# A change to a kernel

A Trainium2 kernel in Tile. Each change is traced through the code before it is run; then its result is given, and at the end why.

## The inputs

From the reference program:

~~~python
D_MODEL = 1024
BATCH = 1
SEQ = 256
DEPTH = 2
POOL_WINDOWS = (2, 4, 8, 16)
POOL_GROUP = 64
POOL_WIDTH = POOL_GROUP * len(POOL_WINDOWS)
ATTN_HEADS = 4
ATTN_HEAD_DIM = 64
ATTN_WIDTH = ATTN_HEADS * ATTN_HEAD_DIM
IDX_HEADS = 8
IDX_DIM = 64
TOPK_MAX = 256
Q_BLOCK = 128
HGRN_HEADS = 4
HGRN_EXPAND = 128
HGRN_HEAD_V = 128
HGRN_KW = HGRN_HEADS * HGRN_EXPAND
HGRN_VW = HGRN_HEADS * HGRN_HEAD_V
HGRN_CHUNK = 64
KEY_MAX = 1.0 - 1e-6
REL_BUCKETS = 32
REL_MAX_DIST = 128
D_FF = 2816
N_SUB = 3
DN_ALPHA = (2 * DEPTH) ** 0.25
DN_BETA = (8 * DEPTH) ** -0.25
LN_EPS = 1e-5
RMS_EPS = 1e-6
MIX_WIDTH = POOL_WIDTH + ATTN_WIDTH + HGRN_VW
MIX_IN_WIDTHS = (POOL_WIDTH, ATTN_WIDTH, ATTN_WIDTH, ATTN_WIDTH, IDX_HEADS * IDX_DIM, IDX_DIM, IDX_HEADS,
                 HGRN_KW, HGRN_KW, HGRN_VW, HGRN_VW, 3 * D_MODEL)
MIX_IN_WIDTH = sum(MIX_IN_WIDTHS)
MIX_SPLITS = tuple(int(s) for s in np.cumsum(MIX_IN_WIDTHS)[:-1])
GRID_W = 64
CTX_LEN = 256
N_ODD = DEPTH // 2
def setup_inputs(seed=0):
    out = dict(first_inputs(seed))
    for name, value in second_inputs(seed + 1).items():
        if name != "x":
            out[name + "_2"] = value
    return out
def setup_inputs(seed=0):
    import zlib
    import numpy as np
    out = dict(_drawn_inputs(seed))
    spreads = {}
    factors = {'b_ada': 4.404,
     'pool_scale': 8.0,
     'hgrn_lb': 8.0,
     'hgrn_norm_g': 8.0,
     'norm_ffn_g_2': 3.151,
     'ffn_conv_b_2': 7.749,
     'gla_ab_2': 8.0,
     'ml_conv_b_2': 8.0,
     'gla_norm_g_2': 7.296,
     'ml_norm_g_2': 4.635,
     'ssd_conv_b_2': 7.152,
     'ssd_d_2': 8.0,
     'ssd_norm_g_2': 3.626}
    for name, (base, spread) in spreads.items():
        noise = np.random.default_rng([zlib.crc32(name.encode()), seed]).standard_normal(out[name].shape)
        drawn = base * np.exp(spread * noise) if base else spread * noise
        out[name] = jnp.asarray(drawn.astype(out[name].dtype))
    for name, factor in factors.items():
        out[name] = (out[name] * factor).astype(out[name].dtype)
    return out
~~~

## The kernel

This version passes the check below. Parts that the changes do not touch are left out, as marked.

~~~python
import math
from contextlib import ExitStack
from itertools import chain, cycle, islice
import numpy as np
import concourse.bass as bass
import concourse.tile as tile
from concourse import mybir
from concourse._compat import with_exitstack
F32 = mybir.dt.float32
F32R = mybir.dt.float32r
U8 = mybir.dt.uint8
AF = mybir.ActivationFunctionType
OP = mybir.AluOpType
AX = mybir.AxisListType
T = 256
D = 1024
KT = 8
DFF = 2816
FT = DFF // 128
ALPHA = 4.0 ** 0.25
LEVELS = (2, 4, 8, 16, 32, 64, 128)
NEG = -3.0e38
# ... lines 23 to 29 stand in the diff
EVEN_OFF = dict(gq=0, gk=256, gv=512, gg=1024, mq=1536, mk=2048, mv=2560, mo=3072, mg=3584)
MIX_OFF = dict(a=0, q=256, k=512, v=768, qi=1024, ki=1536, wi=1600, hq=1608, hf=2120, hi=2632, hg=3144, gates=3656)
def _consts():
    u = np.arange(128)[:, None]
    t = np.arange(128)[None, :]
    f = lambda m: m.astype(np.float32)
    parts = dict(
        ident=f(u == t), flip=f(u + t == 127), off4=0.25 * f(u != t),
        cap=np.where(u >= t, 3.4e38, NEG).astype(np.float32),
        mneg_b=np.where(u >= t, 0.0, -BIG).astype(np.float32),
    )
    levf, levb, mf, mb = [], [], [], []
    for L in LEVELS:
        mt = (t // L) * L + L // 2
        right = t >= mt
        levf.append(f(np.where(right, (u >= mt) & (u <= t), (u > t) & (u < mt))))
        levb.append(f(np.where(right, (u >= mt) & (u < t), (u >= t) & (u < mt))))
        same = (u // L) == (t // L)
        s_left = u < (u // L) * L + L // 2
        tr = np.nonzero(right[0])[0]
        tl = np.nonzero(~right[0])[0]
# ... lines 51 to 53 left out
    masks = np.concatenate(mf + mb, axis=1)
    small = np.concatenate(list(parts.values()), axis=1)
    offs = {k: i * 128 for i, k in enumerate(parts)}
    both = dict(ones=np.ones((128, 128), np.float32), cf=f(u <= t), sf=f(u > t), cb=f(u >= t), sb=f(u < t))
    lev = np.concatenate(levf + levb + list(both.values()), axis=1)
    boffs = {k: 1792 + i * 128 for i, k in enumerate(both)}
    pool = []
    for w in WINDOWS:
        s, tt = u, t
        band0 = ((s <= tt) & (s > tt - w)) / np.minimum(tt + 1, w) - (s == tt)
# ... lines 64 to 66 left out
    pool = np.concatenate(pool, axis=1)
    dist = np.maximum(np.arange(384) - 127, 0)
    d32 = np.maximum(dist, 1).astype(np.float32)
    large = 16 + (np.log(d32 / np.float32(16)) / np.float32(np.log(8.0)) * np.float32(16)).astype(np.int32)
    bucket = np.where(dist < 16, dist, np.minimum(large, 31))
    onehot = f(np.arange(32)[:, None] == bucket[None, :])
    onehot = np.ascontiguousarray(onehot[:, ::-1])
    return small, offs, boffs, lev, masks, pool, onehot
_SMALL, _OFF, _BOFF, _LEV, _MASK, _POOL, _OH = _consts()
_CONSTS = {"c_small": _SMALL, "c_lev": _LEV, "c_mask": _MASK, "c_pool": _POOL, "c_oh": _OH}
_COLV = (
    ("c", 8), ("c_2", 8), ("c_ctx_2", 8), ("b_ada", 144), ("ln_g", 48), ("ln_b", 48), ("mod_b_2", 96),
# ... lines 79 to 95 left out
class _K:
    def __init__(self, ctx, tc, I, out, dbg=None):
        self.ctx, self.tc, self.nc, self.I, self.out, self.dbg = ctx, tc, tc.nc, I, out, dbg or {}
        en = ctx.enter_context
        self.cp = en(tc.tile_pool(name="consts", bufs=1))
        self.wraw = en(tc.tile_pool(name="wraw", bufs=3))
        self.wsp = en(tc.tile_pool(name="wsplit", bufs=3))
        self.st = en(tc.tile_pool(name="stream", bufs=1))
        self.pp = en(tc.tile_pool(name="psum", bufs=2, space=bass.MemoryType.PSUM))
        self.dram = en(tc.tile_pool(name="scratch", bufs=1, space=bass.MemoryType.DRAM))
# ... lines 106 to 113 stand in the diff
    def fill(self, units):
        self.credit += units
        while self.credit >= self.pace:
            self.credit -= self.pace
            next(self.filler, None)
    def run(self, gen):
        for _ in gen:
            pass
    def weave(self, *gens):
        gens = [[g, n, 0] for g, n in gens]
        while gens:
            x = min(gens, key=lambda x: (x[2] + 0.5) / x[1])
            x[2] += 1
            try:
                next(x[0])
# ... lines 129 to 132 left out
    def mm(self, out, lhsT, rhs, start=True, stop=True):
        self.nc.tensor.matmul(out, lhsT, rhs, start=start, stop=stop)
    def ps(self, shape, tag="mm"):
        return self.pp.tile(shape, F32, tag=tag, name=tag, bufs=dict(mm=2, acc=3, aux=2, gv=1)[tag])
    def tt(self, out, a, b, op, eng=None):
        (eng or self.nc.vector).tensor_tensor(out=out, in0=a, in1=b, op=op)
    def mul(self, out, a, b, eng=None):
        self.tt(out, a, b, OP.mult, eng)
    def add(self, out, a, b, eng=None):
        self.tt(out, a, b, OP.add, eng)
    def sub(self, out, a, b, eng=None):
        self.tt(out, a, b, OP.subtract, eng)
    def stt(self, out, a, s, b, op0, op1, **kw):
        self.nc.vector.scalar_tensor_tensor(out, a, s, b, op0=op0, op1=op1, **kw)
    def ts(self, out, a, s1, s2=None, op0=OP.mult, op1=OP.bypass, eng=None):
        if s2 is None:
            (eng or self.nc.vector).tensor_scalar(out, a, s1, None, op0=op0)
        else:
            (eng or self.nc.vector).tensor_scalar(out, a, s1, s2, op0=op0, op1=op1)
    def act(self, out, a, f=AF.Copy, **kw):
        self.nc.scalar.activation(out, a, f, **kw)
    def silu2(self, out, p, th):
        self.act(th, p, AF.Tanh, scale=0.5)
        self.stt(out, th, 1.0, p, OP.add, OP.mult)
# ... lines 157 to 159 left out
    def col(self, name, i, n=1):
        o = _COLO[name] + i
        return self.colv[:, o:o + n]
    def c(self, name):
        if name in _BOFF:
            return self.wr(name).bitcast(F32)
        o = _OFF[name]
        return self.small[:, o:o + 128]
    def wr(self, name):
# ... lines 169 to 175 stand in the diff
    def tmp(self, shape, tag="tof"):
        return self.st.tile(shape, F32, tag=tag, name=tag, bufs=2)
    def setup(self):
        nc, I, cp = self.nc, self.I, self.cp
        self.small = cp.tile([128, _SMALL.shape[1]], F32, name="small")
        self.ones1 = cp.tile([128, 1], F32, name="ones1")
        nc.vector.memset(self.ones1, 1.0)
        self.ident = self.c("ident")
# ... lines 184 to 186 left out
        self.cond = cp.tile([128, 24], F32, name="cond")
        with self.tc.tile_pool(name="start", bufs=4) as self.sup:
            self.mods = {(l, j): [cp.tile([128, 8], F32, name=f"m{q}{l}{j}") for q in "AB"] for l in range(2) for j in range(3)}
            self.gates = {k: self.dram.tile([1, D], F32, name=f"gate{k[0]}{k[1]}") for k in self.mods}
            loads = self.start_loads()
            next(loads)
            raw = self.sup.tile([128, 1, 128], F32, tag="vraw", name="vraw", bufs=1)
            self.vectors(0, 1, raw, [nc.scalar, nc.sync],
                         lambda: nc.scalar.dma_start(self.small[:, :128], I["c_small"][:, :128]))
# ... lines 196 to 201 stand in the diff
        nb = -(-_NCOL // 128)
        raw = pool.tile([128, 16, 128], F32, tag="big", name="vraw", bufs=1)
        self.vectors(1, nb, raw, [nc.scalar])
        nc.sync.dma_start(self.small[:, 128:], I["c_small"][:, 128:])
        for n, k in (("hgrn_norm_g", 8), ("gla_norm_g_2", 4)):
            self.ts(self.col(n, 0, k), self.col(n, 0, k), 0.5)
        self.lev = cp.tile([128, _LEV.shape[1]], F32R, name="levr")
        self.mask = cp.tile([128, _MASK.shape[1]], U8, name="mask")
        for dst, src in ((self.lev, I["c_lev"]), (self.mask, I["c_mask"])):
# ... lines 211 to 224 stand in the diff
        yield from second
    def vectors(self, b0, b1, raw, engs, loads=None):
        nc = self.nc
        for name, size in _COLV:
            src, o, r = self.I[name], _COLO[name], 0
            while r < size:
                b, q = divmod(o + r, 128)
                n = min(128 - q, size - r)
                m = (size - r) // 128 if n == 128 and b0 <= b else 1
                if b0 <= b < b1:
                    s = bass.AP(tensor=src.tensor, offset=src.offset + r * 128, ap=[[128, n], [128 * 128, m], [1, 128]])
                    engs[0].dma_start(raw[q:q + n, b - b0:b - b0 + m], s)
                    engs = engs[1:] + engs[:1]
                r += n * m
        if loads is not None:
            loads()
        for b in range(b0, b1, 4):
            p = self.ps([128, 512], "aux")
            n = min(512, _NCOL - b * 128, (b1 - b) * 128)
            for o in range(0, n, 128):
# ... lines 245 to 275 stand in the diff
        for h in range(2):
            for c in (1, 0):
                c0 = c * D + h * 512
                for k0 in range(0, KT, 4):
                    raw = self.sup.tile([128, 4, 512], F32, tag="sraw", name="sraw", bufs=8)
                    self.nc.sync.dma_start(raw, w[k0 * 128:(k0 + 4) * 128, c0:c0 + 512].rearrange("(a p) n -> p a n", p=128))
                    self.start += [(h, c, k0 + i, raw[:, i]) for i in range(4)]
                    yield
        self.x = self.st.tile([128, 2, D], F32, tag="r", name="r", bufs=1)
        self.nc.sync.dma_start(self.x, self.by_t(self.I["x"][0]))
    def start_mod(self, A, B):
        p = self.ps([128, 2, 8], "acc")
        for i, (h, c, k, raw) in enumerate(self.start):
            s = self.cond[:, k:k + 1]
            o = lambda j: p[:, c, h * 4 + j:h * 4 + j + 1]
            if k == 4:
                for j in range(4):
                    self.mm(o(j), raw[:, j * 128:(j + 1) * 128], s, i + j == 4, False)
            elif k == 0:
                acc = self.sup.tile([128, 512], F32, tag="sacc", name="sacc", bufs=4)
                self.act(acc, raw, AF.Copy, scale=s)
            else:
                self.stt(acc, raw, s, acc, OP.mult, OP.add)
            if k == KT - 1:
                for j in range(4):
                    self.mm(o(j), acc[:, j * 128:(j + 1) * 128], self.ones1, False, i == len(self.start) - 1 and j == 3)
        for c, out, plus in ((1, A, 1.0), (0, B, 0.0)):
# ... lines 303 to 329 stand in the diff
        r = raw[:, :a * n].rearrange("p (a n) -> p a n", a=a)
        if prep is not None:
            prep(r)
        else:
            self.nc.sync.dma_start(r, src)
        return r
# ... lines 336 to 352 left out
    def kcols(self, w, c0, n):
        return w[:, c0:c0 + n].rearrange("(k p) n -> p k n", p=128)
    def prod_T(self, p, W, hT, ks=range(KT)):
        for k in ks:
            self.mm3(p, (W[0][:, k], W[1][:, k]), (hT.h[:, k], hT.l[:, k]), k == ks[0], k == ks[-1])
    def dense_T(self, hT, w, c0, n, evac, prep=None):
        for b in range(0, n, 256):
            m = min(256, n - b)
            r = self.load(self.kcols(w, c0 + b, m) if prep is None else None, (KT, m), prep)
# ... lines 362 to 368 left out
    def dense_rows(self, hT, w, c0, n, evac, prep=None):
        for b in range(0, n, 256):
            m = min(256, n - b)
            r = self.load(self.kcols(w, c0 + b, m) if prep is None else None, (KT, m), prep)
            ps = [self.ps([128, 256]) for _ in range(2)]
            for k0 in (0, 4):
                W = self.wsplit(r[:, k0:k0 + 4])
                for t in range(2):
                    s = slice(t * 128, t * 128 + 128)
                    for k in range(4):
                        kk = k0 + k
                        self.mm3(ps[t][:, :m], (hT.h[:, kk, s], hT.l[:, kk, s]), (W[0][:, k], W[1][:, k]),
                                 kk == 0, kk == KT - 1)
# ... lines 382 to 385 left out
    def dense_out(self, stat, nk, w, evac, nt=2, both=False, tag="acc"):
# ... lines 387 to 389 left out
        tags = iter((tag, tag, "acc", "gv") * 2)
        acc = {}
        for kb, h in steps:
            m = next((b for b in kbs if b > kb), nk) - kb
            if kb == 0:
                for t in range(nt):
                    acc[h, t] = self.ps([128, 512], next(tags))
                if nt == 2 and not both:
                    tags = iter((tag, tag))
# ... lines 399 to 401 left out
            for a, t in [(a, t) for t in range(nt) for a in range(m)] if last else [(a, t) for a in range(m) for t in range(nt)]:
                k = kb + a
                G = stat(k)
                s = slice(t * 128, t * 128 + 128)
# ... lines 406 to 412 left out
    def to_T(self, n, A, B, hT, full=None):
        for k0 in range(0, KT, 2):
            p = self.ps([128, 2, T], "aux")
            f = p if full is None else full[:, k0:k0 + 2]
            for t in range(2):
                for k in (0, 1):
                    self.nc.tensor.transpose(p[:, k, t * 128:(t + 1) * 128],
                                             n[:, t, (k0 + k) * 128:(k0 + k + 1) * 128], self.ident)
            for k in (0, 1):
                a, b = A[:, k0 + k:k0 + k + 1], B[:, k0 + k:k0 + k + 1]
                if k:
                    self.ts(f[:, k], p[:, k], a, b, OP.mult, OP.add)
                else:
                    self.act(f[:, k], p[:, k], AF.Identity, scale=a, bias=b)
            self.split(hT.h[:, k0:k0 + 2], hT.l[:, k0:k0 + 2], f)
        return hT
    def rstd(self, out, var, eps):
        n = var.shape[-1]
        self.ts(out, var, eps, None, op0=OP.add)
# ... lines 432 to 434 left out
    def ffn(self, hT, w_in, w_out, post, tail, more):
        with self.tc.tile_pool(name="ffn", bufs=1) as fp:
            G = fp.tile([128, FT, T], F32R, name="gh")
            L = fp.tile([128, FT, T], F32R, name="gl")
            for j in range(0, FT, 2):
                rg = self.load(self.kcols(w_in, j * 128, 256), (KT, 256))
                ru = self.load(self.kcols(w_in, DFF + j * 128, 256), (KT, 256))
                more(fp, j)
                for i in range(2):
                    p = self.ps([128, 2, T])
                    m = slice(i * 128, i * 128 + 128)
                    for q, r in enumerate((rg, ru)):
# ... lines 447 to 455 left out
    def affine(self, i, r, alpha):
        both = lambda a: a[:, None, :].to_broadcast([128, 2, 512])
        for h in range(2):
            s = slice(h * 512, h * 512 + 512)
            gb = self.st.tile([128, 2, 512], F32, tag="G", name="lngb", bufs=1)
            for j, v in enumerate(("ln_g", "ln_b")):
                src = self.I[v][i // 3, i % 3, s]
                self.nc.sync.dma_start(gb[:, j], bass.AP(tensor=src.tensor, offset=src.offset, ap=[[0, 128], [1, 512]]))
            self.stt(r[:, :, s], r[:, :, s], alpha, both(gb[:, 0]), OP.mult, OP.mult)
            yield
            self.stt(r[:, :, s], both(gb[:, 1]), alpha, r[:, :, s], OP.mult, OP.add)
            yield
    def residual(self, i, r):
        if i:
            yield from self.affine(i - 1, r, ALPHA)
        else:
            for t in range(2):
                self.ts(r[:, t], r[:, t], ALPHA)
            yield
    def post_ln(self, r, Grow):
        stats = self.st.tile([128, 2, 2, 6], F32, tag="stats", name="stats", bufs=2)
        G = self.rows(self.st, Grow, D, "G")
        def evac(h, t, acc):
            s = slice(h * 512, h * 512 + 512)
# ... lines 480 to 482 left out
        def finish():
            mv = self.st.tile([128, 2, 4], F32, tag="mv", name="mv", bufs=2)
            for t in range(2):
                self.nc.vector.bn_aggr(mv[:, t, 0:2], stats[:, t])
                self.rstd(mv[:, t, 2:3], mv[:, t, 1:2], 1e-5)
                self.stt(mv[:, t, 3:4], mv[:, t, 0:1], -1.0, mv[:, t, 2:3], OP.mult, OP.mult)
                s = slice(0, 512)
                self.act(r[:, t, s], r[:, t, s], AF.Identity, scale=mv[:, t, 2:3], bias=mv[:, t, 3:4])
                s = slice(512, D)
                self.ts(r[:, t, s], r[:, t, s], mv[:, t, 2:3], mv[:, t, 3:4], OP.mult, OP.add)
# ... lines 493 to 516 stand in the diff
        l, j = divmod(i, 3)
        self.lo_pool = LO_POOL[i]
        self.pace = PACE[i]
        rest = self.residual(i, self.cur)
        st = {}
        def post():
# ... lines 523 to 528 stand in the diff
            st["f"]()
            if nxt:
                self.operand(i + 1)
            for part in PARKED[i] if i < len(PARKED) else ():
                self.run(self.park(part, pool))
        def more(pool, step):
            if step in (8, 10, 12, 14):
                next(rest, None)
# ... lines 537 to 548 left out
        if j == 1:
            self.mixer(l, hT, post, tail, more)
        else:
            self.ffn(hT, I["ffn_w_in"][l, j // 2], I["ffn_w_out"][l, j // 2], post, tail, more)
    def mix_setup(self):
        nc, I = self.nc, self.I
# ... lines 555 to 559 left out
        p = self.ps([128, 512], "aux")
# ... lines 561 to 563 left out
        self.relrow = d = self.dram.tile([4, 384], F32, name="relrow")
        nc.sync.dma_start(d, row[:4, :384])
    def bias_setup(self):
        nc, d = self.nc, self.relrow
        hank = self.st.tile([128, 4, T], F32, tag="G", name="hank", bufs=1)
        nc.sync.dma_start(hank, bass.AP(tensor=d.tensor, offset=d.offset + 1, ap=[[1, 128], [384, 4], [1, T]]))
        for h in range(2):
            p = self.ps([128, 512], "aux")
            self.mm(p, self.c("flip"), hank[:, 2 * h:2 * h + 2].rearrange("p a b -> p (a b)"))
            self.act(self.relb[:, 2 * h:2 * h + 2].rearrange("p a b -> p (a b)"), p)
    def lower_bound(self):
        nc, I = self.nc, self.I
        e = self.st.tile([128, 2, 512], F32, tag="G", name="lbe", bufs=1)
        src = I["hgrn_lb"]
        nc.sync.dma_start(e, bass.AP(tensor=src.tensor, offset=src.offset, ap=[[0, 128], [512, 2], [1, 512]]))
# ... lines 579 to 587 left out
        self.ts(self.omlb, m, -1.0, 1.0, OP.mult, OP.add)
    def mixer(self, l, hT, post, tail, more):
        I = self.I
        w = I["mix_w_in"][l]
        sgd = self.dram.tile([128, 24, T], F32, name=f"sg{l}")
        with self.tc.tile_pool(name="mix", bufs=1) as mp:
            YH = mp.tile([128, KT, T], F32R, name="yh")
            YL = mp.tile([128, KT, T], F32R, name="yl")
            with self.tc.tile_pool(name="mixin", bufs=1) as hp:
# ... lines 597 to 603 left out
            with self.tc.tile_pool(name="merge", bufs=1) as gp:
                self.merge(l, gp, YH, YL, sgd, post, more)
                tail(gp)
    def mixer_rest(self, l, h, hT, w, hp, YH, YL, sgd):
        h["sil"] = sil = hp.tile([128, 2, 512], F32, tag="key", name="hsil", bufs=1)
        yield from self.dense_rows(hT, w, MIX_OFF["hg"], 512,
                                   lambda b, m, t, p: self.silu2(sil[:, t, b:b + m], p, self.tmp([128, T], "g")))
        yield from self.pool_mix(l, hT, w, hp, YH, YL)
        def ev(i, p):
            if i % 2 == 0:
                self.sgt = hp.tile([128, 2, T], F32, tag="sgt", name="sgt", bufs=1)
            self.act(self.sgt[:, i % 2], p, AF.Tanh, scale=0.5)
# ... lines 616 to 619 left out
        I = self.I
# ... lines 621 to 634 left out
                p2 = self.ps([128, T], "aux")
# ... lines 636 to 678 left out
            p = self.ps([128, 2, 2, 2, 64], "acc")
# ... lines 680 to 691 left out
                p = self.ps([128, 2, 128], "acc")
# ... lines 693 to 710 left out
        self.act(v, v, AF.Ln, scale=-1.0, bias=1.0)
# ... lines 712 to 718 left out
            p = self.ps([128, 2, T], "aux")
# ... lines 720 to 723 left out
        return dict(gh=gh, gl=gl, qT=qT, v=v, kT=kT)
# ... lines 725 to 737 left out
                    p = self.ps([128, 512], "acc")
# ... lines 739 to 760 left out
            p = self.ps([128, 128], "acc")
            self.mm(p, Z[:, 0, 7], Z[:, 1, 7])
            self.act(S[:, 2], p)
            po = self.ps([128, 2, 128], "acc")
# ... lines 765 to 772 left out
    def head_norm(self, p, mult, eps=1e-6):
# ... lines 774 to 790 left out
    def attention_in(self, hT, w, ap):
# ... lines 792 to 794 left out
        wT = self.tmp([128, T], "silu")
# ... lines 796 to 804 left out
        p = self.ps([128, 2, 8], "aux")
# ... lines 806 to 809 left out
    def attention(self, a, hT, w, ap, YH, YL):
# ... lines 811 to 816 left out
        for t in (1, 0):
# ... lines 818 to 820 left out
            for h in range(0, 8, 4):
                rl = [ap.tile([128, 2, T], F32, tag="rl", name="rl", bufs=2) for _ in range(2)]
                for a in range(2):
                    p = self.ps([128, 2, T], "aux")
# ... lines 825 to 827 left out
                for hh in range(h, h + 4):
                    s = wi[:, t, hh:hh + 1]
                    x = rl[hh % 2][:, (hh - h) // 2, :n]
                    if hh == 0:
                        self.ts(sc[:, :n], x, s)
                    else:
                        self.stt(sc[:, :n], x, s, sc[:, :n], OP.mult, OP.add)
                yield
            self.ts(sc[:, :n], sc[:, :n], idx_scale)
# ... lines 837 to 843 left out
            self.ts(sc[:, :n], sc[:, :n], LOWEST, None, OP.is_equal)
            self.ts(sc[:, :n], sc[:, :n], 1.0, BIG, OP.subtract, OP.mult)
# ... lines 846 to 848 left out
        yield from self.dense_T(hT, w, MIX_OFF["q"], 512, lambda i, p: self.act(qk[:, i], p))
        yield from self.dense_rows(hT, w, MIX_OFF["v"], 256, lambda b, m, t, p: self.act(v[:, t, b:b + m], p))
        for t in (1, 0):
            n = 128 * (t + 1)
            tok = slice(t * 128, t * 128 + 128)
            sc = scs[t]
            lg = ap.tile([128, 4, T], F32, tag="lg", name="lg", bufs=1)
            for a in range(2):
                p = self.ps([128, 2, T], "aux")
                for j in range(2):
                    self.mm(p[:, j, :n], q[half(a), j, tok], kk[half(a), j, :n])
                self.stt(lg[:, a:4:2, :n], p[:, :, :n], 64 ** -0.5, self.relb[:, a:4:2, T - n:], OP.mult, OP.add)
# ... lines 861 to 863 left out
            for h in range(4):
                self.act(lg[:, h, :n], lg[:, h, :n], AF.Exp, bias=mx[:, 0, h:h + 1], accum_out=mx[:, 1, h:h + 1])
            nc.vector.reciprocal(mx[:, 2], mx[:, 1])
            for h in range(4):
                self.ts(lg[:, h, :n], lg[:, h, :n], mx[:, 2, h:h + 1])
            yield
            yb = self.ps([128, 2, 128], "aux")
            for h in range(4):
                p = self.ps([128, T], "aux")
                pt = ap.tile([128, T], F32, tag="pt", name="pt", bufs=2)
                for s in range(t + 1):
                    nc.tensor.transpose(p[:, s * 128:(s + 1) * 128], lg[:, h, s * 128:(s + 1) * 128], self.ident)
# ... lines 876 to 882 left out
    def pool_mix(self, l, hT, w, ap, YH, YL):
        nc, I = self.nc, self.I
        a = ap.tile([128, 2, T], F32, name="pa")
        yield from self.dense_rows(hT, w, MIX_OFF["a"], 256, lambda b, m, t, p: self.act(a[:, t, b:b + m], p))
# ... lines 887 to 891 left out
        for j in range(2):
# ... lines 893 to 895 left out
            for g in range(2):
                o = slice(g * 64, g * 64 + 64)
                gs = slice((2 * j + g) * 64, (2 * j + g) * 64 + 64)
# ... lines 899 to 904 left out
            self.mm(p2, pw[:, j], f)
            f2 = self.tmp([128, T], "silu")
            self.ts(f2, p2, self.col("pool_scale", l * 2 + j))
            self.split(YH[:, j], YL[:, j], f2)
            yield
    def second_mods(self):
# ... lines 911 to 917 stand in the diff
                for q, cc, plus in ((0, c + 1, 1.0), (1, c, 0.0)):
                    yield from self.gemv_cols(w, cc * D, [8, 16][:ns], self.col("mod_b_2", layer * 48 + cc * 8, 8),
                                              [M[:, s, q] for s in range(ns)], plus)
                for s in range(ns):
                    self.mul(M[:, s, 0], M[:, s, 0], self.col(g, layer * 8, 8))
                    self.mods2[layer, j, s] = (M[:, s, 0], M[:, s, 1])
                cc = c + 2
                ns = 1 if layer else 2
                rows = self.dram.tile([ns, D], F32, name=f"gates2{layer}{j}")
                for s in range(ns):
                    self.gates2[layer, j, s] = rows[s]
                yield from self.gemv_rows(w, cc * D, [8, 16][:ns], self.col("mod_b_2", layer * 48 + cc * 8, 8), rows)
    def square_sum(self, x, ss):
        junk = self.tmp([128, x.shape[-1]])
        self.act(junk, x, AF.Square, accum_out=ss)
# ... lines 933 to 938 left out
    def rms(self, ss):
# ... lines 940 to 942 left out
        self.ts(v, v, 1.0 / D, None)
        self.rstd(v, v, 1e-6)
        return v
    def rms_rows(self, x, ss, n):
        v = self.rms(ss)
        for t in range(2):
            self.act(n[:, t, :512], x[:, t, :512], AF.Copy, scale=v[:, t:t + 1])
            self.ts(n[:, t, 512:], x[:, t, 512:], v[:, t:t + 1])
    def gated(self, r, G, ss=None):
        def evac(h, t, acc):
            s = slice(h * 512, h * 512 + 512)
            self.mul(acc, acc, G[:, s])
            self.add(r[:, t, s], r[:, t, s], acc)
            if ss is not None:
                self.square_sum(r[:, t, s], ss[:, t, h:h + 1])
        return evac
    def softlogs(self, zs, spaces):
        for z, a in zip(zs, spaces):
            self.stt(a, z, -1.0, z, OP.mult, OP.min)
        for a in spaces:
            self.act(a, a, AF.Exp)
        for a in spaces:
            self.act(a, a, AF.Ln, bias=1.0)
        for z, a in zip(zs, spaces):
            self.stt(z, z, 0.0, a, OP.min, OP.subtract)
    def conv3(self, p, wname, w0, stride, bname, bi, out):
        v = lambda a: a.rearrange("p (s t) -> p s t", t=T)
        self.act(out, p, AF.Identity, scale=self.col(wname, w0 + stride), bias=self.col(bname, bi))
        self.stt(v(out)[:, :, 1:], v(p)[:, :, :T - 1], self.col(wname, w0), v(out)[:, :, 1:], OP.mult, OP.add)
        self.stt(v(out)[:, :, :T - 1], v(p)[:, :, 1:], self.col(wname, w0 + 2 * stride), v(out)[:, :, :T - 1], OP.mult, OP.add)
        self.silu2(out, out, p)
    def gla_in(self, o, hT, s, gp, ep):
        nc, I = self.nc, self.I
# ... lines 976 to 983 left out
        self.add(one, self.ident[:, 16:17], self.ident[:, 48:49])
        yield from self.dense_T(hT, w, 0, 80, lambda i, p: self.act(r1T[:80], p[:80], AF.Identity, bias=one[:80]), prep=prep)
        o["qT"] = qT = gp.tile([128, 2, T], F32, tag="gq", name="gq", bufs=1)
        o["kT"] = kT = gp.tile([128, 2, T], F32, tag="gk", name="gk", bufs=1)
        vs = self.sp.tile([128, 2, D], F32, tag="big", name="gvsil", bufs=1)
        o["v"], o["sil"] = v, sil = vs[:, :, 0:512], vs[:, :, 512:D]
        def ev(i, p):
            if i < 2:
                self.act(qT[:, i], p, AF.Copy, scale=64 ** -0.5)
            else:
                self.act(kT[:, i - 2], p)
        yield from self.dense_T(hT, w, EVEN_OFF["gq"], 512, ev)
        o["gates"] = gates = ep.tile([128, 2, 16], F32, tag="mgates", name="mgates", bufs=2)
        gb = self.rows(gp, I["ml_gate_b_2"][0], 16, "gateb")
        p = self.ps([128, 2, 16], "aux")
        for t in range(2):
            nc.tensor.transpose(p[:, t], r1T[64:80, t * 128:(t + 1) * 128], self.ident[64:80, 64:80])
        self.add(gates, p, gb[:, None, :].to_broadcast([128, 2, 16]))
        yield from self.dense_rows(hT, w, EVEN_OFF["gv"], 512, lambda b, m, t, p: self.act(v[:, t, b:b + m], p))
# ... lines 1003 to 1011 left out
            p = [self.ps([128, 256], "aux") for _ in range(2)]
# ... lines 1013 to 1027 left out
    def gla(self, o, s, gp, Y):
# ... lines 1029 to 1033 left out
        for j in range(2):
            ZF = gp.tile([128, 2, 2, 128], F32, tag="gzf", name="gzf", bufs=1)
            S = gp.tile([128, 2, 2, 128], F32, tag="gs", name="gs", bufs=1)
            X = gp.tile([128, 2, 2, 128], F32, tag="gx", name="gx", bufs=1)
# ... lines 1038 to 1040 left out
            for qc, kc, d in dirs:
                Z = gp.tile([128, 2, 8, 128], F32, tag="gz", name="gz", bufs=1)
                cs = slice(d * 256 + j * 128, d * 256 + j * 128 + 128)
                for t in range(2):
                    late = t == (1 - d)
                    mm2 = lambda p, c, tt, a, b: (self.mm(p, lah[:, tt, cs], c, a, False),
                                                  self.mm(p, lal[:, tt, cs], c, False, b))
                    p = self.ps([128, 512], "acc")
                    mm2(p, self.lev[:, d * 896:d * 896 + 512], t, True, True)
                    self.act(Z[:, t, 0:4].rearrange("p a b -> p (a b)"), p, AF.Exp)
                    p = self.ps([128, 512], "acc")
# ... lines 1052 to 1054 left out
                    p = self.ps([128, 128], "acc")
# ... lines 1056 to 1081 left out
                    p = self.ps([128, 128], "acc")
# ... lines 1083 to 1087 left out
                    p = self.ps([128, 2, 128], "acc")
# ... lines 1089 to 1091 left out
                    p = self.ps([128, 256], "acc")
# ... lines 1093 to 1100 left out
                po = self.ps([128, 2, 128], "acc")
# ... lines 1102 to 1124 left out
        nc, I = self.nc, self.I
# ... lines 1126 to 1142 left out
    def mlstm(self, o, s, ep, Y, big):
        nc = self.nc
        qT, kT, v1, gates = (o[k] for k in ("mq", "mk", "v1", "gates"))
# ... lines 1146 to 1152 left out
            p = self.ps([128, 2, T], "aux")
# ... lines 1154 to 1169 left out
            p = self.ps([128, 2, 3, 4], "aux")
# ... lines 1171 to 1197 left out
                p = self.ps([128, 2, 128], "aux")
# ... lines 1199 to 1208 left out
                    pst = self.ps([128, 130], "aux")
# ... lines 1210 to 1213 left out
                pe = self.ps([128, 3, 128], "aux")
# ... lines 1215 to 1227 left out
                pn = self.ps([128, 2, 130], "gv")
# ... lines 1229 to 1235 left out
                    pi = self.ps([128, 2, 130], "gv")
# ... lines 1237 to 1265 left out
        while (0, 0, 1) not in getattr(self, "mods2", ()):
# ... lines 1267 to 1309 left out
    def even(self, xc):
        nc, I = self.nc, self.I
        hc, hl = self.hc, self.hl
        with self.tc.tile_pool(name="even", bufs=1) as ep:
# ... lines 1314 to 1321 left out
            with self.tc.tile_pool(name="gla", bufs=1) as gp:
# ... lines 1323 to 1350 left out
            with self.tc.tile_pool(name="late", bufs=1) as lp:
# ... lines 1352 to 1370 left out
    def conv_ffn(self, layer, ss, xc=None):
        nc, I = self.nc, self.I
# ... lines 1373 to 1377 left out
        with self.tc.tile_pool(name="cffn", bufs=1) as fp:
# ... lines 1379 to 1439 left out
        nc, I = self.nc, self.I
# ... lines 1441 to 1445 left out
        p = self.ps([128, 4, 64], "aux")
# ... lines 1447 to 1474 left out
            p2 = self.ps([128, 4, 128], "gv")
# ... lines 1476 to 1482 left out
        p = self.ps([128, 4, 128], "gv")
# ... lines 1484 to 1487 left out
    def odd_group(self, o, g, K, gp, Y, big):
# ... lines 1489 to 1516 left out
        for t in range(2):
            tok = slice(t * 128, t * 128 + 128)
            p = self.ps([128, 128], "aux")
# ... lines 1520 to 1528 left out
            for hq in range(2):
                h0 = g * 8 + hq * 4
                pe = self.ps([128, 512], "aux")
# ... lines 1532 to 1546 left out
                for a in range(4):
                    c0 = (hq * 4 + a) * 64
                    self.mm(py[:, c0:c0 + 64], E[:, a], x[:, t, c0:c0 + 64])
# ... lines 1550 to 1561 left out
            self.act(y, z[:, t], AF.Square, accum_out=ss)
            self.ts(ss, ss, 1.0 / 512, None)
            self.rstd(ss, ss, 4e-6)
            self.ts(z[:, t], z[:, t], ss)
            yield
        for _ in self.rows_to_T(z, [self.col("ssd_norm_g_2", g * 4 + k) for k in range(4)], lambda k: Y[:, g * 4 + k], "aux"):
            yield
    def odd(self):
        nc, I = self.nc, self.I
        hT = self.hT
        with self.tc.tile_pool(name="odd", bufs=1) as gp:
# ... lines 1573 to 1577 left out
            for _ in range(3):
                next(first)
# ... lines 1580 to 1584 left out
            next(first)
# ... lines 1586 to 1588 left out
            p = self.ps([128, 2, 64], "aux")
            q = [slice(d * 32, d * 32 + 32) for d in range(2)]
# ... lines 1591 to 1594 left out
            self.stt(wendc, wendc, 0.25, dtc, OP.mult, OP.mult)
            p = self.ps([128, 3, 2, 64], "aux")
            for d in range(2):
                for i, c in enumerate((("cf", "sf"), ("cb", "sb"))[d]):
# ... lines 1599 to 1603 left out
            self.stt(wend, wend, 0.25, dt, OP.mult, OP.mult)
# ... lines 1605 to 1611 left out
            G = self.rows(self.st, self.gates2[1, 0, 0], D, "G")
# ... lines 1613 to 1616 left out
            self.weave((self.odd_group(o, 3, K, gp, Y, "mm"), 14), (islice(out, 5), 3))
            split(12)
            self.run(out)
        return ss
    def second_block(self):
        xc = self.dram.tile([128, 2, D], F32, name="xc")
        with self.tc.tile_pool(name="second", bufs=1) as self.sp:
            with self.tc.tile_pool(name="evenT", bufs=1) as self.hp:
                self.hl = self.pair(self.hp, KT, T, "hl")
# ... lines 1626 to 1632 stand in the diff
                ss, css = self.even(xc)
            self.dump("s000", self.r)
            self.dump("s100", xc)
            with self.tc.tile_pool(name="restT", bufs=1) as hp:
                self.hT = self.pair(hp, KT, 2 * T, "hT")
                self.hl, self.hc = self.hT.tokens(slice(0, T)), self.hT.tokens(slice(T, 2 * T))
                self.context(xc, css, self.mods2[0, 1, 1])
                self.layers(xc, ss)
    def layers(self, xc, ss):
# ... lines 1642 to 1653 left out
        for t in range(2):
            for h in range(2):
                s = slice(h * 512, h * 512 + 512)
                self.stt(r[:, t, s], r[:, t, s], v[t], G[:, s], OP.mult, OP.mult)
                self.nc.sync.dma_start(self.by_t(self.out[0])[:, t, s], r[:, t, s])
@with_exitstack
def _body(ctx, tc, I, out, dbg=None):
    k = _K(ctx, tc, I, out, dbg)
    k.gctx = tc.tile_pool(name="gemv", bufs=2, side="right")
    k.gp = k.gctx.__enter__()
# ... lines 1664 to 1666 left out
_INS = (
    "x", "c", "w_ada", "b_ada", "ln_g", "ln_b", "ffn_w_in", "ffn_w_out", "mix_w_in", "pool_w", "pool_scale", "rel_bias",
    "hgrn_lb", "hgrn_norm_g", "w_branch", "w_out", "c_2", "ctx_2", "c_ctx_2", "mod_w_2", "mod_b_2", "norm_mix_g_2",
    "norm_ffn_g_2", "final_norm_g_2", "ffn_w_up_2", "ffn_conv_w_2", "ffn_conv_b_2", "ffn_w_down_2", "even_w_in_2",
    "gla_a1_2", "gla_a2_2", "gla_ab_2", "ml_conv_w_2", "ml_conv_b_2", "ml_gate_b_2", "gla_norm_g_2", "ml_norm_g_2",
    "even_w_out_2", "ssd_w_in_2", "ssd_conv_w_2", "ssd_conv_b_2", "ssd_dt_bias_2", "ssd_a_log_2", "ssd_d_2",
    "ssd_norm_g_2", "ssd_w_out_2",
)
def kernel(**inputs):
    import concourse.bacc as _bacc
# ... lines 1677 to 1684 stand in the diff
    with tile.TileContext(nc) as tc:
        _body(tc, I, out)
    r = _run(nc, [arrays], core_ids=[0])
    return r.results[0]["out_0_dram"]
~~~

## The check

Each version is built for the chip and then run in the instruction-level simulator with its race detector on. The run must end, and the outputs must be finite and agree with the reference within bounds. A version can fail by a data race, a semaphore race, a deadlock, NaN or inf, wrong values, a read of memory that it has not written, or a refusal by the build. The simulator fills memory that was never written with NaN and refuses most reads of bytes that still belong to an earlier tile. Tile gives a tile its slot at its first write; tiles of one tag take their slots in the order in which the code first writes them, while other ready work may be reordered; a deadlock over slots is found when the kernel is built.

## Change 1, to the kernel above

~~~diff
--- before.py
+++ after.py
@@ -23,7 +23,7 @@
 LOWEST = -3.4e38
 BIG = 1.0e30
 WINDOWS = (2, 4, 8, 16)
-PACE = (6, 6.5, 8, 7, 7.5, 6.5)
+PACE = (1.5, 1.625, 2, 1.75, 1.875, 1.625)
 LO_POOL = (4, 4, 4, 4, 4, 5)
 PARKED = ((), (0,), (1, 2), (3, 4), (5,))
 FIRST_PARKED = [bool(x) for x in PARKED].index(True)
@@ -106,8 +106,7 @@
         self.gp = None
         self.nsplit = 0.0
         self.lo_pool = 4
-        self.filler, self.credit, self.pace = iter(()), 0, 6
-        self.late = None
+        self.filler, self.credit, self.pace = iter(()), 0, 1.5
     def dump(self, name, ap):
         if name in self.dbg:
             self.nc.gpsimd.dma_start(self.dbg[name], ap)
@@ -169,7 +168,6 @@
         o = _BOFF[name]
         return self.lev[:, o:o + 128]
     def rows(self, pool, src, n, tag, bufs=1):
-        self.flush()
         t = pool.tile([128, n], F32, tag=tag, name=tag, bufs=bufs)
         self.nc.sync.dma_start(t, bass.AP(tensor=src.tensor, offset=src.offset, ap=[[0, 128], [1, n]]))
         return t
@@ -196,6 +194,7 @@
             self.run(loads)
             self.act(self.cond, self.col("c", 0, 24), AF.Silu)
             self.start_mod(*self.mods[0, 0])
+            self.cond_rows()
         self.filler = self.all_mods()
     def more_setup(self, pool):
         nc, I, cp = self.nc, self.I, self.cp
@@ -211,14 +210,14 @@
             n = dst.shape[1]
             for o in range(0, n, 1024):
                 m = min(1024, n - o)
-                raw = self.gp.tile([128, 1024], F32, tag="graw", name="craw", bufs=3)
+                raw = self.gp.tile([128, 1024], F32, tag="graw", name="craw", bufs=2)
                 nc.sync.dma_start(raw[:, :m], src[:, o:o + m])
                 nc.vector.tensor_copy(dst[:, o:o + m], raw[:, :m])
     def all_mods(self):
         second = self.second_mods()
         for k in self.mods:
             if k == (1, 0):
-                yield from islice(second, 5)
+                yield from islice(second, 17)
             if k != (0, 0):
                 yield from self.first_mod(*k)
             yield from self.first_gate(*k)
@@ -245,31 +244,38 @@
                 m = min(128, n - o)
                 nc.tensor.transpose(p[:, o:o + m], raw[:m, b - b0 + o // 128], self.ident[:m, :m])
             nc.vector.tensor_copy(self.colv[:, b * 128:b * 128 + n], p[:, :n])
-    def gemv(self, w, c0, conds):
-        self.flush()
-        accs = [self.gp.tile([128, 512], F32, tag=f"acc{i}", name=f"acc{i}", bufs=1) for i in range(len(conds))]
-        for k0 in range(0, KT, 2):
-            raw = self.gp.tile([128, 2, 512], F32, tag="graw", name="graw", bufs=3)
-            self.nc.sync.dma_start(raw, w[k0 * 128:(k0 + 2) * 128, c0:c0 + 512].rearrange("(a p) n -> p a n", p=128))
-            for a in range(2):
-                k = k0 + a
-                for acc, cd in zip(accs, conds):
-                    s = self.cond[:, cd + k:cd + k + 1]
-                    if k == 0:
-                        self.act(acc, raw[:, a], AF.Copy, scale=s)
-                    else:
-                        self.stt(acc, raw[:, a], s, acc, OP.mult, OP.add)
-        return accs
+    def cond_rows(self):
+        self.crow = self.dram.tile([24, 128], F32, name="crow")
+        p = self.ps([24, 128], "aux")
+        self.nc.tensor.transpose(p, self.cond, self.ident)
+        r = self.sup.tile([24, 128], F32, tag="crow", name="crow", bufs=1)
+        self.act(r, p)
+        self.nc.scalar.dma_start(self.crow, r)
+        self.having = None
+    def spread(self, conds):
+        two = conds[0] > 0
+        if self.having != two:
+            self.having = two
+            self.cb = self.gp.tile([128, 2, D], F32, tag="cb", name="cb", bufs=1)
+            n = 1 + two
+            self.nc.sync.dma_start(self.cb[:, :n], bass.AP(tensor=self.crow.tensor, offset=self.crow.offset + (D if two else 0),
+                                                          ap=[[0, 128], [D, n], [1, D]]))
+        return [self.cb[:, cd // 16] for cd in conds]
+    def gemv(self, wT, c0, conds, outs):
+        for k in range(KT):
+            cb = self.spread(conds)
+            raw = self.gp.tile([128, D], F32, tag="graw", name="graw", bufs=2)
+            self.nc.sync.dma_start(raw, wT[c0 + k * 128:c0 + k * 128 + 128])
+            for c, out in zip(cb, outs):
+                x = raw if c is cb[-1] else self.gp.tile([128, D], F32, tag="gx", name="gx", bufs=1)
+                self.stt(x, raw, 1.0, c, OP.mult, OP.mult, accum_out=out[:, k:k + 1])
+            if k < KT - 1:
+                yield
     def gemv_cols(self, w, c0, conds, bias, outs, plus=0.0):
-        for h in range(2):
-            s = slice(h * 4, h * 4 + 4)
-            accs = self.gemv(w, c0 + h * 512, conds)
-            p = self.ps([128, 2, 4], "gv")
-            for i, (acc, out) in enumerate(zip(accs, outs)):
-                for k in range(4):
-                    self.mm(p[:, i, k:k + 1], acc[:, k * 128:(k + 1) * 128], self.ones1)
-                self.stt(out[:, s], p[:, i], plus, bias[:, s], OP.add, OP.add)
-            yield
+        yield from self.gemv(w, c0, conds, outs)
+        for out in outs:
+            self.stt(out, out, plus, bias, OP.add, OP.add)
+        yield
     def start_loads(self):
         self.start = []
         w = self.I["w_ada"][0]
@@ -303,27 +309,17 @@
             self.stt(out, p[:, c], plus, self.col("b_ada", c * 8, 8), OP.add, OP.add)
     def gemv_rows(self, w, c0, conds, bias, out, scale=1.0, plus=0.0):
         n = len(conds)
-        for h in range(2):
-            accs = self.gemv(w, c0 + h * 512, conds)
-            p = self.ps([128, 2, 4], "gv")
-            u = self.gp.tile([128, 2, 4], F32, tag="gu", name="gu", bufs=2)
-            for i, acc in enumerate(accs):
-                for k in range(4):
-                    self.mm(p[:, i, k:k + 1], acc[:, k * 128:(k + 1) * 128], self.ones1)
-                self.stt(u[:, i], p[:, i], plus, bias[:, h * 4:h * 4 + 4], OP.add, OP.add)
-            def rest(h=h, u=u):
-                q = self.ps([8, 128], "gv")
-                r = self.gp.tile([8, 128], F32, tag="gr", name="gr", bufs=2)
-                self.nc.tensor.transpose(q[:4 * n], u.rearrange("p i k -> p (i k)")[:, :4 * n], self.ident)
-                self.ts(r[:4 * n], q[:4 * n], scale)
-                for i in range(n):
-                    self.nc.sync.dma_start(out[i, h * 512:h * 512 + 512].rearrange("(k p) -> k p", p=128), r[4 * i:4 * i + 4])
-            self.late = rest
-            yield
-    def flush(self):
-        late, self.late = self.late, None
-        if late is not None:
-            late()
+        u = self.gp.tile([128, 2, 8], F32, tag="gu", name="gu", bufs=1)
+        yield from self.gemv(w, c0, conds, [u[:, i] for i in range(n)])
+        for i in range(n):
+            self.stt(u[:, i], u[:, i], plus, bias, OP.add, OP.add)
+        yield
+        q = self.ps([16, 128], "gv")
+        r = self.gp.tile([16, 128], F32, tag="gr", name="gr", bufs=1)
+        self.nc.tensor.transpose(q[:8 * n], u.rearrange("p i k -> p (i k)")[:, :8 * n], self.ident)
+        self.act(r[:8 * n], q[:8 * n], AF.Copy, scale=scale)
+        for i in range(n):
+            self.nc.sync.dma_start(out[i].rearrange("(k p) -> k p", p=128), r[8 * i:8 * i + 8])
     def load(self, src, shape, prep=None):
         a, n = shape
         raw = self.wraw.tile([128, 2048], F32, tag="raw", name="raw")
@@ -493,24 +489,31 @@
         return evac, finish
     def first_mod(self, l, j):
         A, B = self.mods[l, j]
-        w, i = self.I["w_ada"][l], l * 3 + j
+        i = l * 3 + j
         for c, out, plus in ((1, A, 1.0), (0, B, 0.0)):
-            yield from self.gemv_cols(w, (j * 3 + c) * D, [0], self.col("b_ada", l * 72 + (j * 3 + c) * 8, 8), [out], plus)
+            yield from self.gemv_cols(self.I["c_adaT"][l], (j * 3 + c) * D, [0], self.col("b_ada", l * 72 + (j * 3 + c) * 8, 8), [out], plus)
         u = self.gp.tile([128, 8], F32, tag="mu", name="mu", bufs=1)
         self.mul(u, A, self.col("ln_b", i * 8 - 8, 8))
         self.add(B, B, u)
         self.mul(A, A, self.col("ln_g", i * 8 - 8, 8))
+        self.ready.add(f"mod{l}{j}")
     def first_gate(self, l, j):
         c = (j * 3 + 2) * D
-        yield from self.gemv_rows(self.I["w_ada"][l], c, [0], self.col("b_ada", l * 72 + (j * 3 + 2) * 8, 8), self.gates[l, j], 0.5, 1.0)
+        yield from self.gemv_rows(self.I["c_adaT"][l], c, [0], self.col("b_ada", l * 72 + (j * 3 + 2) * 8, 8), self.gates[l, j], 0.5, 1.0)
+        self.ready.add(f"gate{l}{j}")
+    def need(self, what):
+        while what not in self.ready:
+            next(self.filler)
     def first_block(self, n):
         self.cur = self.x
+        self.ready = {"mod00"}
         with self.tc.tile_pool(name="first", bufs=1) as self.fbp:
             self.operand(0)
             for i in range(n):
                 self.sub_block(i, self.hT, i + 1 < n)
     def operand(self, i, hT=None):
         self.hT = self.pair(self.fbp, KT, T, "hT") if hT is None else hT
+        self.need("mod%d%d" % divmod(i, 3))
         self.to_T(self.cur, *self.mods[divmod(i, 3)], self.hT)
     def sub_block(self, i, hT, nxt, before=None):
         I = self.I
@@ -523,6 +526,7 @@
             if before is not None:
                 before()
             self.run(rest)
+            self.need(f"gate{l}{j}")
             evac, st["f"] = self.post_ln(self.cur, self.gates[l, j][0])
             return evac
         def tail(pool):
@@ -911,7 +915,7 @@
         I = self.I
         self.mods2, self.gates2 = {}, {}
         for layer in range(2):
-            w = I["mod_w_2"][layer]
+            w = I["c_modT"][layer]
             for j, (c, g) in enumerate(((0, "norm_mix_g_2"), (3, "norm_ffn_g_2"))):
                 ns = 1 if layer and j else 2
                 M = self.cp.tile([128, 2, 2, 8], F32, name=f"mod2{layer}{j}")
@@ -1626,7 +1630,6 @@
                 self.operand(5, self.hl)
                 self.sub_block(5, self.hl, False, lambda: self.load_context(self.sp, self.hp))
                 self.run(self.filler)
-                self.flush()
                 self.gctx.__exit__(None, None, None)
                 self.r = self.cur
                 self.lo_pool = 5
@@ -1677,8 +1680,9 @@
     from concourse.bass_utils import run_bass_kernel_spmd as _run
     nc = _bacc.Bacc("TRN2", target_bir_lowering=False, num_devices=1)
     arrays, I = {}, {}
-    for name in _INS + tuple(_CONSTS):
-        a = np.ascontiguousarray(_CONSTS[name] if name in _CONSTS else inputs[name])
+    more = dict(_CONSTS, c_adaT=np.swapaxes(inputs["w_ada"], 1, 2), c_modT=np.swapaxes(inputs["mod_w_2"], 1, 2))
+    for name in _INS + tuple(more):
+        a = np.ascontiguousarray(more[name] if name in more else inputs[name])
         arrays[f"in_{name}_dram"] = a
         I[name] = nc.dram_tensor(f"in_{name}_dram", a.shape, mybir.dt.from_np(a.dtype), kind="ExternalInput").ap()
     out = nc.dram_tensor("out_0_dram", (1, T, D), F32, kind="ExternalOutput").ap()
~~~

### Trace

1. The hunks, in order.
   - `PACE` and the initial `pace` are divided by four. `self.late` and `flush()` go, along with the calls in `rows`, `gemv` and `second_block`.
   - `cond_rows()` is added in `setup`. It uses DRAM tile `crow`, a PSUM "aux" tile [24,128] and a `sup` tile "crow".
   - The "graw" tag drops from 3 buffers to 2, in `more_setup` and in `gemv`.
   - `islice(second, 5)` becomes `islice(second, 17)`.
   - `gemv` becomes a generator over row blocks of a transposed weight. Tags are "cb" (bufs=1, 8 KiB), "graw" (bufs=2, 4 KiB) and "gx" (bufs=1, 4 KiB), and it accumulates into `out[:, k:k+1]`.
   - `gemv_cols` adds the bias afterwards. `gemv_rows` uses "gu" [128,2,8] with bufs=1, "gr" [16,128] with bufs=1 and PSUM "gv" [16,128].
   - `first_mod`, `first_gate` and `second_mods` read `c_adaT` and `c_modT`. `ready` and `need` are added, and the kernel builds the two transposed inputs.

2. Does the transposed weight give the right product? `c_adaT[l]` has rows equal to output columns and 1024 entries per row. `wT[c0 + k*128 : +128]` puts output column c0+128k+p on partition p, with the contraction along the free axis. The accumulator lands in `out[:, k]`. The old code placed output block 4h+k in column 4h+k, the same layout, so this holds.

3. Does the broadcast condition match? `cond` is [128,24], so the transpose gives row k equal to `cond[:, k]`. Flattened, element k*128+p is `cond[p,k]`, which is contraction index k*128+p of its vector. For `[0]` the offset is 0. For `[8,16]` the offset is D with n=2, ending at 3072 = 24*128, inside `crow`. `cd // 16` gives 0, 0, 1 for 0, 8, 16. `crow` is written by `dma_start(self.crow, r)` before the first `spread`, since the filler is only created after `cond_rows()`. The indices close.

4. Are operands legal? The transpose reads SBUF and writes an "aux" PSUM tile, and ScalarE moves it to SBUF before the DMA, so no DMA touches PSUM. In `gemv`, all inputs are SBUF at partition 0. `c is cb[-1]` compares objects from the same list, so the last condition overwrites `raw` and an earlier one writes "gx". The first product therefore reads `raw` intact. In `gemv_rows`, the "gv" tile has 8n rows, at most 16, which fits [16,128].

5. Do gates and modulations exist before use? `need("mod..")` and `need("gate..")` draw from the filler until the name is in `ready`. `mod00` is seeded and `gate00` is the first thing the filler makes. The DMA of the gate row is issued when the generator continues past its last `yield`, just before `ready.add`, so `rows` is traced after it. The removed `flush` had done that job; `need` covers it.

6. Space in `gp`: before, acc0+acc1 4 KiB, graw 12 KiB and small tiles; now 8+8+4 KiB and small tiles, about 3.5 KiB more. The pools around it are partly left out, so no total can be formed.

7. Where does `islice(second, 17)` stop? `gemv` yields after k=0..6, seven times, and `gemv_cols` adds one, making 8. `second_mods` for (0,0) runs two `gemv_cols`, which is 16 yields. The 17th `next` sets `mods2[0, 0, s]`, creates the gate DRAM rows and enters `gemv_rows`. There u = "gu" is made (call it uA), and k=0 runs with conds `[8, 16]`, writing `uA[:, 0, 0:1]` and `uA[:, 1, 0:1]` by `accum_out`. Then it yields. So `second` is parked with uA holding the only "gu" slot, and k=1..7, the bias and the transpose are still to come.

8. Can the cb switch hurt there? The next work is `first_mod(1, 0)` with conds `[0]`. `spread` makes a new "cb" tile, and the previous one has no later reader, because each k calls `spread` again. "graw" and "gx" of k=0 are likewise finished. The sixteen steps of `first_mod(1,0)` pass, as their outputs live in `mods`.

9. What does `first_gate(1, 0)` meet? Its `gemv_rows` makes a second "gu" tile, uB, with bufs=1. Its first write is the k=0 `stt` with `accum_out`. It needs uA's release, which depends on all of uA's accessors. Those include k=1..7 of the parked generator, and `all_mods` reaches them only at `yield from second`, after (1,0), (1,1) and (1,2) are done.

10. Could the scheduler pull uA's remaining work ahead of uB? uA's k=1 product needs its "graw" tile. Tiles of that tag are first written in code order, and all eight of uB's loads come before it. uB's k=0 and k=1 loads take both slots. The k=2 load needs k=0 or k=1 released, hence the `stt` of one of them, and both wait for "gu". uA's k=1 also needs a fresh two-condition "cb", whose sole slot is held by the one-condition tile until uB's products have read it. The cycle is closed: uB waits for uA's last reader, and uA's next writer waits for slots behind uB.

11. Did the old stopping point have this? `islice(second, 5)` also stopped inside `gemv_rows`, but after a complete half. The accs were consumed before the `yield`, and the remaining use of "gu" was in `self.late`. The next `gemv` called `flush()` first, and "gu" had two buffers. Both protections are removed here.

12. Can pacing avoid it? Pace only changes when the generator is advanced, not the order inside `all_mods`. `need("gate10")` or the final `run(self.filler)` forces that order in any case.

13. Weighing: indices, layout and gate readiness hold. The space question cannot be totalled. The slot cycle on "gu" follows from the printed lines on every schedule and should be found when the kernel is built, so the forecast is a deadlock.

Verdict before the run: it deadlocks (chance of passing: 4 in 100).

### Result

The version deadlocked.

~~~text
DeadlockException: Deadlock detected!
Tile cb_9178 (needed by I-9179, InstDMACopy from kernel.py::261) is waiting for a slot of tag 'cb' (without tag= or offset=, a tile's tag is its name) of pool 'gemv' (bufs=1); all of that tag's slots are held by cb_4624.
Tile gu_5779 (needed by I-5782, InstTensorScalarPtr from kernel.py::145) is waiting for a slot of tag 'gu' (without tag= or offset=, a tile's tag is its name) of pool 'gemv' (bufs=1); all of that tag's slots are held by gu_4582.
Tile graw_5914 (needed by I-5915, InstDMACopy from kernel.py::268) is waiting for a slot of tag 'graw' (without tag= or offset=, a tile's tag is its name) of pool 'gemv' (bufs=2); all of that tag's slots are held by graw_5780, graw_5845.
Tile acc_9496 (needed by I-9510, InstMatmult from kernel.py::133) is waiting for a slot of tag 'acc' (without tag= or offset=, a tile's tag is its name) of pool 'psum' (bufs=3); all of that tag's slots are held by acc_9255, acc_9256, acc_9495.
Tile wh_9542 (needed by I-9544, InstActivation from kernel.py::152) is waiting for a slot of tag 'wh' (without tag= or offset=, a tile's tag is its name) of pool 'wsplit' (bufs=3); all of that tag's slots are held by wh_9499, wh_9503, wh_9538.
Tile raw_9653 (needed by I-9654, InstDMACopy from kernel.py::330) is waiting for a slot of tag 'raw' (without tag= or offset=, a tile's tag is its name) of pool 'wraw' (bufs=3); all of that tag's slots are held by raw_9536, raw_9575, raw_9614.
If the tiles on a line above must be live at the same time, raise bufs= for their tag or give some of them another tag.
  line 1689, in kernel: with tile.TileContext(nc) as tc:
~~~

## Trying a fix

Steps 7, 9 and 10 found it: gu_4582 is uA, gu_5779 uB; graw_5914 is uB's k=2 load behind graw_5780 and graw_5845, while cb_9178, for the resumed uA, waits on cb_4624. Parking after 16 steps, between the generators, leaves no "gu" tile open.

~~~diff
--- before.py
+++ after.py
@@ -218,5 +218,5 @@
         for k in self.mods:
             if k == (1, 0):
-                yield from islice(second, 17)
+                yield from islice(second, 16)
             if k != (0, 0):
                 yield from self.first_mod(*k)
~~~

Sixteen steps end at the last yield of the second gemv_cols, whose M lives in cp; every gemv_rows then runs to its end before another makes "gu". mods2[0, 0, s] now appears only on resumption, and the printed while loop on (0, 0, 1) likely draws the filler until then. Space in gp is unchanged from the failing version. A fault hidden behind the deadlock, in left-out lines, remains the main risk. Chance of passing: 86 in 100.

The patched version passed the check.

The pass confirms that parking after 16 steps removes the deadlock in the check; the patched version was not run on a chip. It cures the fault, since no "gu" tile spans the parking. It gives up the first gate product ahead of `first_mod(1, 0)` and the earlier entry in `mods2`. That the `while` loop draws the filler was a guess at a left-out line.

## Why change 1 failed

The deciding rule is that a slot is freed only after its tile's last accessor, and tiles of one tag are first written in code order. Before the change, `flush()` at the head of the next `gemv` traced the parked row's remaining transpose, and two "gu" buffers let the next row start. The "acc", "wh" and "raw" lines of the message are likely followers.

On a chip. The build stops while the instructions are being ordered, so no program exists and nothing reaches a chip.

The trace in hindsight. Steps 7, 9 and 10 decided it; steps 7 and 9 hold, and so does the cycle of step 10. So do the counts: 7 + 1 yields per `gemv_cols`, 16 for two, and about 3.5 KiB of growth (4096 - 512 bytes, leaving out padding). Step 10 is loose on one point: the one-condition "cb" tile serves every `[0]` row up to `first_gate(1, 2)`, so it is held longer than uB's products need it, which only widens the cycle. Step 6 left the space open because pools are left out; the patched version passes with the same tiles in `gp`, so the space was there. That pass also supports steps 2 to 5 on layout, operands and readiness within the check's bounds.

To carry over. When a generator gains yields inside the life of a tile, or a helper that finished its deferred work is removed, find where each `islice` count now parks it. Then compare the tiles still live there with `bufs` for every tag the next users of the same code allocate.
